# A change to a kernel

A Trainium2 kernel in raw Bass. Each change is traced through the code before it is run; then its result is given, and at the end why.

## The inputs

From the reference program:

~~~python
D_MODEL = 1024
BATCH = 1
SEQ = 128
DEPTH = 1
DEC_BATCH = 1
DEC_SEQ = 256
PAST_LEN = 128
GRID_W = 64
D_CONV = D_MODEL
D_RNN = D_MODEL
N_RNN_HEADS = 8
RNN_HEAD_DIM = D_RNN // N_RNN_HEADS
CONV_MIX_W = 3
CONV_MIX_LEFT = 1
RNN_CONV_W = 4
RNN_CONV_LEFT = 2
RG_C = 8.0
N_GROUPS = 4
EXPERTS_PER_GROUP = 8
N_EXPERTS = N_GROUPS * EXPERTS_PER_GROUP
TOP_K = 2
D_EXPERT = 512
EPS = 1e-6
D_IN = 3 * D_CONV + 2 * D_RNN + 2 * D_MODEL
IN_SPLITS = (D_CONV, 2 * D_CONV, 3 * D_CONV, 3 * D_CONV + D_RNN, 3 * D_CONV + 2 * D_RNN,
             3 * D_CONV + 2 * D_RNN + D_MODEL)
F32 = jnp.float32
kernel_name = 'hybrid_conv_rglru_hmoe_diffusion_step'
~~~

The reference program's inputs, by name, type and shape:

~~~text
x_prompt: float32 [1, 128, 1024]
x_sample: float32 [1, 256, 1024]
state_rnn: float32 [1, 1, 2, 1024]
c: float32 [1, 1024]
c_ctx: float32 [1024]
w_ada: float32 [1, 1024, 6144]
b_ada: float32 [1, 6144]
g_norm1: float32 [1, 1024]
g_norm2: float32 [1, 1024]
w_in: float32 [1, 1024, 7168]
conv_w: float32 [1, 3, 1024]
w_conv_out: float32 [1, 1024, 1024]
rnn_conv_w: float32 [1, 4, 1024]
rnn_conv_b: float32 [1, 1024]
w_gate_a: float32 [1, 2, 8, 128, 128]
b_gate_a: float32 [1, 2, 1024]
w_gate_x: float32 [1, 2, 8, 128, 128]
b_gate_x: float32 [1, 2, 1024]
lam: float32 [1, 2, 1024]
w_rnn_out: float32 [1, 1024, 1024]
w_o: float32 [1, 1024, 1024]
w_router_group: float32 [1, 1024, 4]
b_router_group: float32 [1, 4]
w_router_expert: float32 [1, 1024, 32]
b_router_expert: float32 [1, 32]
w1: float32 [1, 32, 1024, 512]
w3: float32 [1, 32, 1024, 512]
w2: float32 [1, 32, 512, 1024]
g_final: float32 [1024]
~~~

## The kernel

This version passes the check below. Parts that the changes do not touch are left out, as marked.

~~~python
from contextlib import ExitStack
import concourse.bass as bass
from concourse import mybir
F32 = mybir.dt.float32
F32R = mybir.dt.float32r
U32 = mybir.dt.uint32
I32 = mybir.dt.int32
ALU = mybir.AluOpType
ACT = mybir.ActivationFunctionType
AX_X = mybir.AxisListType.X
P = 128
EPS = 1e-6
RG_C = 8.0
GRID_W = 64
def layer_program(nc, x_prompt, x_sample, state_rnn, c, c_ctx, w_ada, b_ada, g_norm1, g_norm2, w_in,
# ... lines 16 to 18 left out
    D = w_o.shape[1]
# ... lines 20 to 22 left out
    TT = T // P
    KD = D // P
# ... lines 25 to 28 left out
    JF = FE // P
    assert NP_TOK == P and D == 1024 and FE == 512 and NS_TOK % GRID_W == 0
    CW = 512
    CT = CW // P
# ... lines 33 to 36 left out
    QUART = KD * CW // 4
    BANKS = 8
# ... lines 39 to 43 left out
    CAP = 64
    OB = 4
    OC = (T - CAP) // OB
    OT = OB * OC
    assert CAP + OT == T
# ... lines 49 to 51 left out
    CVW, RCW, RCB, BGA, BGX, LAM, NPAR = 96, 120, 152, 160, 176, 192, 208
    NPA = 96
    h2_dram = nc.dram_tensor("h2_rows", [T, D], F32).ap()
    oy_dram = nc.dram_tensor("overflow_rows", [NE * OT, D], F32).ap()
# ... lines 56 to 65 left out
    U_COL = {"b": 0, "c": D, "v": 2 * D, "xr": 3 * D, "g": 4 * D, "ma": 5 * D, "mb": 6 * D}
# ... lines 67 to 76 left out
    WO_ON = [("wo", 0, 0), ("wo", 0, 1), ("x1T", 0, 0), ("x1T", 0, 1), ("wo", 1, 0), ("route", 0), ("wo", 1, 1),
             ("rank", 0), ("x1T", 1, 0), ("x1T", 1, 1), ("wo", 2, 0), ("route", 1), ("x1T", 2, 0), ("wo", 2, 1),
             ("rank", 1), ("x1T", 2, 1), ("route", 2), ("rank", 2), ("count",), ("x0",), ("list",)]
# ... lines 80 to 96 left out
                if j > 4:
                    stream.append(("adaC", j - 1))
                chunks.append(("ada", j))
                stream.append(("adaR", j))
    stream += [("adaC", 11)]
    add_chunk("yb", 0)
    stream += [("modT",), ("rc",)]
    add_chunk("yb", 1)
    add_chunk("ya", 0)
    add_chunk("ya", 1)
    stream += [("state",)]
    NSPLIT = len(chunks)
# ... lines 109 to 114 stand in the diff
    N1 = len(chunks)
    PAIRS = NE // 2
    assert len(N_OF) == len(stream) and N1 % SLOTS == 0 and NQ % SUBS == 0
    with ExitStack() as ctx:
        def sb(name, shape, dt=F32):
            return ctx.enter_context(nc.sbuf_tensor(name, shape, dt))
        def sem(name):
            return ctx.enter_context(nc.semaphore(name))
        CHUNK = 4 * KD * CW
        HALF = P // 2
        assert CAP == HALF
        TROWS = 80
        XW, ZW = KD * HALF, JF * HALF
# ... lines 128 to 131 left out
        sizes = {name: -(-size // 32) * 32 for name, size in sizes.items()}
        arena = sb("arena", [P, sum(sizes.values()) // 4])
        base, at = {}, nc.sbuf_base - sum(sizes.values())
        for name, size in sizes.items():
# ... lines 136 to 139 left out
        ring = over("ring", "ring", [P, SLOTS, KD * CW])
        gate_w = over("gate_w", "gw", [P, KD * CW])
        cp = over("cp", "cp", [P, 2 * 4 * CG])
        h_hl = over("h_hl", "ra", [P, 2, KD, T], F32R)
        mod_sb = over("mod_sb", "gw", [P, 3, 2, D])
        x_T = over("x_T", "ra", [P, KD, HALF])
        zT_buf = over("zT_buf", "ra", [P, ZW], offset=4 * XW)
        slot5 = over("slot5", "ra", [P, KD * CW], offset=MHL)
# ... lines 148 to 154 left out
        slot6 = over("slot6", "lru", [P, KD * CW], offset=4 * KD * T)
        slot7 = over("slot7", "lru", [P, KD * CW], offset=4 * KD * T + CHUNK)
        row_junk = over("row_junk", "lru", [P, D], offset=4 * KD * T + 2 * CHUNK)
        assert 4 * KD * T + 2 * CHUNK + 4 * D <= sizes["lru"] + sizes["sub"]
        oh = sb("oh", [P, 2 * TT * 2 * NE + TT * NE + TT * 2 * 2 * CAP])
        pT = sb("pT", [P, NPAR])
        ident = sb("ident", [P, P])
        ones = sb("ones", [P, P])
        before = sb("before", [P, P])
# ... lines 164 to 166 left out
        assert TT * CAP <= 32 * KD
# ... lines 168 to 181 left out
        rank = sb("rank", [P, TT, 2])
        wts = sb("wts", [P, TT, 2])
        slot_f = sb("slot_f", [P, TT, 2])
        lists = sb("lists", [CAP, NE], U32)
        slot_token = sb("slot_token", [P, NE])
        slot_weight = sb("slot_weight", [CAP, NE])
        token_col = sb("token_col", [P, 4])
        weight_col = sb("weight_col", [CAP, 4])
        idx = [sb(f"idx{s}", [CAP, 1], U32) for s in range(2)]
# ... lines 191 to 193 left out
        bank = [ctx.enter_context(nc.psum_tensor(f"bank{i}", [P, 512], F32)) for i in range(BANKS)]
        x_in_rows = xcy[:, 0:TT * D].rearrange("p (t d) -> p t d", t=TT)
# ... lines 196 to 200 left out
        rank_oh = oh[:, 2 * n_oh + TT * NE:2 * n_oh + TT * NE + TT * 2 * 2 * CAP]\
            .rearrange("p (t k c r) -> p t k c r", t=TT, k=2, c=2)
        sel = cvec[:, :, :].rearrange("p k n -> p (k n)")[:, 0:TT * CAP].rearrange("p (t c) -> p t c", t=TT)
        x1_gained = cp[:, 2 * D:3 * D]
# ... lines 205 to 216 left out
        xs = lru[:, 0:TT * D].rearrange("p (t d) -> p t d", t=TT)
        junk = lru[:, TT * D:TT * D + D]
# ... lines 219 to 222 left out
        G2 = cp[:, 0:2 * D].rearrange("p (c d) -> p c d", c=2)
        gfin = cp[:, 2 * D:3 * D]
        gtmp = xrp[:, :, 0:T]
        xrp_f = xrp[:, :, :].rearrange("p b t -> p (b t)")
        wo_tmp = xrp_f[:, 0:CW]
        par_rows = xrp_f[:, 0:2 * P].rearrange("p (j n) -> p j n", j=2)
        ABUF = 4
        arow = xcy[:, 0:ABUF * CW].rearrange("p (s n) -> p s n", s=ABUF)
        arow_late = oh[:, 0:CW]
        mod_rows = xrp_f[0:2 * 4 * KD, CW:CW + P]
        st_sb = xrp_f[0:16, CW + P:CW + 2 * P]
        le = xrp_f[:, CW:CW + TT * NE].rearrange("p (t e) -> p t e", t=TT)
        rank_m = xrp_f[:, 0:2 * NE].rearrange("p (k e) -> p k e", k=2)
        h2 = xcy[:, 0:2 * D].rearrange("p (b d) -> p b d", b=2)
        x1T = xcy[:, 2 * D:3 * D].rearrange("p (k t) -> p k t", k=KD)
        xg = xcy[:, 0:2 * D].rearrange("p (b d) -> p b d", b=2)
        y_hl = over("y_hl", "lru", [P, 2, CW], F32R)
        y_gated = lru[:, D:D + 3 * CW].rearrange("p (b n) -> p b n", b=3)
        last_gated = xcy[:, 0:4 * CW].rearrange("p (b n) -> p b n", b=4)
        token_oh = [over(f"token_oh{s}", "xrp", [P, T], F32R, offset=4 * T * s) for s in range(2)]
        assert 2 * T <= 2 * (TG + 3) and D + 3 * CW + FE <= KD * T
        sil = lru[0:CAP, D + 3 * CW:D + 3 * CW + FE]
        z_rows = xcy[:, 2 * D:2 * D + FE]
        z = z_rows[0:CAP, :].rearrange("t (j p) -> t p j", j=JF)
# ... lines 247 to 251 left out
        oy = slot5[:, 2048:2048 + D]
        olist_f = slot5[0:OC, 2048 + D:2048 + D + OB * NE].bitcast(U32)
        olist = olist_f.rearrange("p (b e) -> p b e", b=OB)
        yg = ring[:, 0:TT, :].rearrange("p b (k d) -> p b k d", k=KD * CW // D)
        o_rows = ring[:, 3, 0:TT * D].rearrange("p (b d) -> p b d", b=TT)
        o_junk = ring[:, 3, TT * D:(TT + 1) * D]
# ... lines 258 to 262 left out
        tile_done = sem("tile_done")
        bank_free = [sem(f"bank_free{s}") for s in range(BANKS)]
# ... lines 265 to 291 left out
        c_ready = sem("c_ready")
        conv_done = sem("conv_done")
        hg_ready = sem("hg_ready")
        merged_ready = sem("merged_ready")
        selectors = sem("selectors")
        gain_ready = sem("norm2_gain_ready")
        mod_out = sem("modulation_out")
        mod_in = [sem(f"modulation_in{v}") for v in range(4)]
        gfin_in = sem("g_final_in")
        state_out = sem("state_out")
        x1_ready = sem("x1_ready")
        h2_ready = sem("h2_ready")
# ... lines 304 to 309 stand in the diff
        both_ready = sem("both_ready")
        wr_ready = sem("router_times_gain")
        places_ready = sem("places_ready")
        step_p = sem("gpsimd_step")
        onehots_ready = sem("onehots_ready")
        weights_ready = sem("weighted_picks_ready")
        weights_done = sem("slot_weights_summed")
        slot_weights = sem("slot_weights_ready")
        token_cols = sem("token_columns")
        weight_cols = sem("weight_columns")
        bias_in = sem("router_bias_in")
        flag_ready = sem("flag_ready")
        idx_ready = sem("idx_ready")
        gathers_begun = sem("gathers_begun")
        xg_in = [sem(f"xg_in{s}") for s in range(2)]
        xg_used = sem("xg_transposed")
        xT_a = sem("x_blocks_by_scalar")
        xT_v = sem("x_blocks_by_vector")
# ... lines 328 to 368 left out
        def wait_tile(eng, name):
            eng.wait_ge(tile_done, N_OF[name] + 1)
        def wait_read(eng, name):
            n = N_OF[name]
            eng.wait_ge(bank_free[n % BANKS], n // BANKS + 1)
# ... lines 374 to 390 left out
        def write_lo(eng, q, done):
            src, pair = quarter(q)
            eng.wait_ge(hi_ready, q + 1)
            eng.tensor_tensor(pair[:, 1], src, pair[:, 0].bitcast(F32), ALU.subtract).then_inc(done, 1)
# ... lines 395 to 401 left out
                    wait_split(eng, SUBS - 1)
                wait_split(eng, 4 * SPLIT.index(n) + 3)
            else:
                wait_tile(eng, ("wo", TT - 1, chunks[n][1]))
        def chunk_src(kind, half):
            if kind == "ada":
                return ada_v[:, :, CW * half:CW * (half + 1)]
            if kind in U_COL:
                a = U_COL[kind] + CW * half
                return win_v[:, :, a:a + CW]
            src = {"ya": wco_v, "yb": wro_v, "wo": wo_v}[kind]
            return src[:, :, CW * half:CW * (half + 1)]
        def slot_k(n):
            return ring[:, n % SLOTS, :].rearrange("p (k n) -> p k n", k=KD)
        SPREAD = (3, 5, 7)
        moe_slots = [ring[:, 0, :], ring[:, 1, :], slot5[:, :], slot7[:, :], slot6[:, :], ring[:, 2, :], ring[:, 3, :],
                     gate_w[:, :]]
        moe_landed = [landed[0], landed[1], landed[4], landed[7], landed[6], landed[2], landed[3], landed[5]]
        IN_RING = (0, 1, 5, 6)
        assert NE % LAP == 0 and 3 * LAP % MSLOTS == 0
        def moe_slot(s, w):
            return (3 * s + w) % MSLOTS
        def wait_weights(eng, i, s, w):
            n = moe_slot(s, w)
            before_moe = N1 // SLOTS if n in IN_RING else 0
            eng.wait_ge(moe_landed[n], 16 * (i * (3 * LAP // MSLOTS) + (3 * s + w) // MSLOTS + 1 + before_moe))
        @block.sync
        def _(eng):
            def rows_of(dst, src, sem_):
                eng.dma_start(dst, src).then_inc(sem_, 16)
# ... lines 432 to 443 left out
            for n, (kind, half) in enumerate(chunks):
# ... lines 445 to 449 left out
                if n == 6:
                    for x, src in enumerate((w_gate_a, w_gate_x)):
# ... lines 452 to 504 left out
            with eng.If(most > CAP):
# ... lines 506 to 519 left out
        def _(eng):
            eng.memset(ident[:, :], 0.0).then_inc(consts, 1)
            eng.memset(ones[:, :], 1.0).then_inc(consts, 1)
            eng.wait_ge(consts, 2)
            eng.affine_select(out=ident[:, :], in_=ident[:, :], compare_op=ALU.not_equal, fill=1.0,
# ... lines 525 to 531 left out
            def gather(e, s):
# ... lines 533 to 535 left out
                eng.indirect_dma_start(out=xg[0:CAP, s, :], out_offset=None, in_=h2_dram[:, :],
                                       in_offset=bass.IndirectOffsetOnAxis(ap=idx[s][:, 0:1], axis=0),
                                       bounds_check=T - 1, oob_is_err=False).then_inc(xg_in[s], 16)
# ... lines 539 to 549 left out
            def times_gain(t, half):
                cols = slice(half * CW, (half + 1) * CW)
# ... lines 552 to 556 left out
            def token_rows(t):
# ... lines 558 to 560 left out
                eng.tensor_scalar(r[:, 50:52], r[:, 46:48], float(NE // 2), float(CAP - 1), ALU.is_ge, ALU.mult)
                then(eng.tensor_scalar(r[:, 52:54], r[:, 52:54], -1.0, None, ALU.add))
                for k in range(2):
                    eng.tensor_scalar(rank_oh[:, t, k, :, :], iota[:, 0:CAP].unsqueeze(1).to_broadcast([P, 2, CAP]),
# ... lines 565 to 574 left out
            wait_read(eng, ("yb", KD - 1))
            eng.wait_ge(mod_in[2], 16)
            times_gain(0, 0)
            times_gain(0, 1)
            times_gain(1, 0)
            token_rows(0)
            times_gain(1, 1)
            times_gain(2, 0)
            token_rows(1)
            times_gain(2, 1)
            token_rows(2)
            wait_read(eng, ("list",))
            eng.wait_ge(flag_ready, 1)
# ... lines 588 to 607 stand in the diff
                    weight_column(i * 4 + s, s)
            eng.wait_ge(added, 6 * (NE - 1))
            for b in range(2, 4):
                eng.wait_ge(gated, 6 * (NE - 1) + b + 1)
                rows = x_rows[:, b // 2, (b % 2) * CW:(b % 2 + 1) * CW]
                eng.tensor_tensor(rows, rows, last_gated[:, b - 2, :], ALU.add).then_inc(added_last, 1)
            eng.wait_ge(flag_ready, 1)
            most = eng.value_load(flag[0:1, 0:1], min_val=0, max_val=T)
            with eng.If(most > CAP):
                eng.wait_ge(o_list, 1)
                with eng.Fori(0, NE) as e:
                    eng.wait_ge(o_end, e + 1)
                    for b in range(OB):
# ... lines 621 to 639 left out
        def _(eng):
            def open_tile(name):
                n = N_OF[name]
                if n >= BANKS:
                    eng.wait_ge(bank_free[n % BANKS], n // BANKS)
                return bank[n % BANKS]
            def transpose_params(j):
                rows = (NPA, NPAR - NPA)[j]
                ps = open_tile(("par", j))
                eng.wait_ge(params_in[j], 16 * (7 if j == 0 else 6))
                eng.transpose(ps[:, 0:rows], par_rows[0:rows, j, :], ident[0:rows, 0:rows])\
                    .then_inc(tile_done, 1)
            def transpose_x(k):
                ps = open_tile(("xT", k))
                eng.wait_ge(xs_ready, TT)
                for t in range(TT):
                    mm = eng.transpose(ps[:, t * P:(t + 1) * P], xs[:, t, k * P:(k + 1) * P], ident[:, :])
                mm.then_inc(tile_done, 1)
            def ada_rows(j):
# ... lines 659 to 665 left out
                mm.then_inc(tile_done, 1)
            def ada_columns(j):
                ps = open_tile(("adaC", j))
                rows = arow[:, j, :] if j < 4 else arow_late
                eng.wait_ge(selectors, 1)
                wait_read(eng, ("adaR", j))
                for m in range(CT):
                    mm = eng.matmul(ps[:, 2 * m:2 * m + 2], rows[:, m * P:(m + 1) * P], selc[:, :],
                                    start=True, stop=True)
                mm.then_inc(tile_done, 1)
            def transpose_mod():
# ... lines 677 to 680 left out
                eng.transpose(ps[0:2 * 4 * KD, 0:P], mod2[:, :, :, :].rearrange("p c v k -> p (c v k)"), ident[:, :])\
                    .then_inc(tile_done, 1)
            def router_constants():
# ... lines 684 to 691 left out
                mm.then_inc(tile_done, 1)
            def first_project(kind, x):
# ... lines 694 to 702 left out
                for m in range(SUBS):
# ... lines 704 to 707 left out
                    mm.then_inc(tile_done, 1)
                project(kind, 0, x, range(SUBS, CT))
            def project(kind, half, x, ms=range(CT), ready=None):
                for m in ms:
                    ps = open_tile((kind, CT * half + m))
                    q = quarter_of(kind, CT * half + m)
                    _, pair = quarter(q)
                    wait_split(eng, q)
                    for k in range(KD):
                        if ready is not None and m == 0:
# ... lines 718 to 722 left out
                    mm.then_inc(tile_done, 1)
            def gates(b):
                for h in (2 * b, 2 * b + 1):
                    eng.wait_ge(xc_ready, h + 1)
                    for d in range(2):
                        for x in range(2):
                            ps = open_tile(("gate", h, d, x))
                            eng.matmul(ps[:, 0:TG], gw[:, x, d, h, :], xc[:, h, :],
                                       start=True, stop=True).then_inc(tile_done, 1)
# ... lines 732 to 735 left out
            for n, item in enumerate(W_IN):
# ... lines 737 to 759 left out
            eng.transpose(ps[0:16, 0:P], stc[:, :], ident[:, :]).then_inc(tile_done, 1)
            def out_rows(t, half, between=()):
# ... lines 762 to 772 left out
                mm.then_inc(tile_done, 1)
            def transpose_x1(t, half):
                ps = open_tile(("x1T", t, half))
                eng.wait_ge(x1_ready, 2 * t + half + 1)
                for m in range(4):
                    k = 4 * half + m
                    mm = eng.transpose(ps[:, m * P:(m + 1) * P], x_rows[:, t, k * P:(k + 1) * P], ident[:, :])
                mm.then_inc(tile_done, 1)
            def route(t):
                ps = open_tile(("route", t))
                eng.wait_ge(wr_ready, 2)
                for k in range(KD):
                    if k % 4 == 0:
                        wait_read(eng, ("x1T", t, k // 4))
# ... lines 787 to 804 stand in the diff
                for u in range(t):
                    eng.matmul(ps[:, 0:NE], ones[:, :], both[:, u, :], start=(u == 0), stop=False)
                eng.matmul(ps[:, 0:NE], before[:, :], both[:, t, :], start=(t == 0), stop=True)\
                    .then_inc(tile_done, 1)
            def count_tokens():
                ps = open_tile(("count",))
                for t in range(TT):
                    mm = eng.matmul(ps[:, 0:NE], ones[:, :], both[:, t, :], start=(t == 0),
                                    stop=(t == TT - 1))
                mm.then_inc(tile_done, 1)
            def list_tokens(ts):
                ps = bank[N_OF[("list",)] % BANKS]
                if ts[0] == 0:
                    open_tile(("list",))
                eng.wait_ge(onehots_ready, ts[-1] + 1)
                eng.wait_ge(places_ready, ts[-1] + 1)
                for t in ts:
                    for k in range(2):
                        mm = eng.matmul(ps[:, 0:NE], rank_oh[:, t, k, :, :].rearrange("p c r -> p (c r)"), tok_oh[:, t, k, :],
                                        start=(t == 0 and k == 0), stop=(t == TT - 1 and k == 1))
                if ts[-1] == TT - 1:
                    mm.then_inc(tile_done, 1)
            def out_with_transposes(t, half, *blocks):
                out_rows(t, half, [("x1T", *b) for b in blocks])
            tile_work = {"x1T": transpose_x1}
            out_rows(0, 0)
            out_rows(0, 1)
            out_with_transposes(1, 0, (0, 0), (0, 1))
            route(0)
            out_rows(1, 1)
            rank_tokens(0)
            out_with_transposes(2, 0, (1, 0), (1, 1))
# ... lines 837 to 858 stand in the diff
                    mm = eng.transpose(bank[b][:, m * P:m * P + TROWS], rows[0:TROWS, k, :], ident[0:TROWS, 0:TROWS])
                mm.then_inc(xg_used, 1)
            def sum_weights():
                eng.wait_ge(weights_ready, TT)
                for t in range(TT):
                    for k in range(2):
                        mm = eng.matmul(bank[7][0:CAP, 0:NE], rank_oh[:, t, k, 0, :], pick[:, t, k, :],
                                        start=(t == 0 and k == 0), stop=(t == TT - 1 and k == 1))
                mm.then_inc(weights_done, 1)
            def spread(i, s, e, bs):
                eng.wait_ge(y_lo_done, e + 1)
                eng.wait_ge(onehot_ready, e + 1)
                for b in bs:
                    t, half = b // 2, b % 2
                    if not (isinstance(i, int) and i == 0 and s == 0 and b < 3):
                        eng.wait_ge(gated, e * 6 + (b - 2))
                    elif b == 2:
                        eng.wait_ge(slot_weights, 1)
                    eng.matmul(bank[SPREAD[b % 3]][:, :], token_oh[s % 2][:, t * P:(t + 1) * P], y_hl[:, half, :],
# ... lines 878 to 885 stand in the diff
                w1_k, w3_k = (moe_slots[moe_slot(s, w)].rearrange("p (k n) -> p k n", k=KD) for w in range(2))
                ps = bank[2]
# ... lines 888 to 895 stand in the diff
            def z_times(i, s, e, first):
                eng.wait_ge(zT_in, e + 1)
                if not first:
                    eng.wait_ge(y_lo_done, e)
                wait_weights(eng, i, s, 2)
                w = moe_slots[moe_slot(s, 2)].rearrange("p (j n) -> p j n", j=JF)
                ps = bank[4]
                for j in range(JF):
                    eng.matmul(ps[0:HALF, :], zT_buf[:, j * HALF:(j + 1) * HALF], w[:, j, 0:CW],
                               start=(j == 0), stop=(j == JF - 1))
                    mm = eng.matmul(ps[HALF:P, :], zT_buf[:, j * HALF:(j + 1) * HALF], w[:, j, CW:D],
                                    start=(j == 0), stop=(j == JF - 1))
                mm.then_inc(y_done, 1)
            def transpose_z(e):
                eng.wait_ge(z_ready, e + 1)
                rows = z_rows.rearrange("t (j p) -> t j p", j=JF)
                for j in range(JF):
                    mm = eng.transpose(bank[6][:, j * P:j * P + TROWS], rows[0:TROWS, j, :], ident[0:TROWS, 0:TROWS])
                mm.then_inc(zT_done, 1)
            def expert(i, s, last=False):
                e = i * LAP + s
                first = isinstance(i, int) and i == 0 and s == 0
# ... lines 918 to 924 stand in the diff
                if not last and not first:
                    transpose_rows(e + 1, 1 - s % 2, 16 * (i * (LAP // 2) + (s + 1) // 2 + (1 - s % 2)))
                spread_before(range(3, 6))
                transpose_z(e)
                z_times(i, s, e, first)
# ... lines 930 to 935 stand in the diff
                for s in range(LAP):
                    expert(i, s)
            for s in range(LAP):
                expert(NE // LAP - 1, s, last=(s == LAP - 1))
            spread(NE // LAP - 1, LAP - 1, NE - 1, range(6))
            eng.wait_ge(flag_ready, 1)
            most = eng.value_load(flag[0:1, 0:1], min_val=0, max_val=T)
            with eng.If(most > CAP):
                eng.wait_ge(added, 6 * NE - 2)
                eng.wait_ge(added_last, 2)
                for b in range(OB):
                    for t in range(TT):
                        for k in range(2):
                            eng.wait_ge(o_onehot, (b * TT + t) * 2 + k + 1)
                            mm = eng.matmul(bank[0][0:OC, b * NE:(b + 1) * NE],
# ... lines 951 to 954 left out
                with eng.Fori(0, NE) as e:
                    eng.wait_ge(o_xg_in, e * (16 * OB) + 16 * OB)
                    for b in range(OB):
                        rows = oxg[0:OC, b, :].rearrange("t (p k) -> t k p", k=KD)
                        eng.wait_ge(o_xgT, e * (2 * OB) + 2 * b + 1)
                        for k in range(KD):
                            mm = eng.transpose(bank[k // 4][:, (k % 4) * OC:(k % 4 + 1) * OC],
                                               rows[:, k, :], ident[0:OC, 0:OC])
# ... lines 963 to 966 left out
                    for j in range(JF):
                        eng.wait_ge(o_z, e * JF + j + 1)
                        for m in range(2):
                            w = ring[:, m, :].rearrange("p (k n) -> p k n", k=KD)
                            for k in range(KD):
                                mm = eng.matmul(bank[2 + m][:, 0:OT], w[:, k, j * P:(j + 1) * P],
# ... lines 973 to 977 left out
                    for b in range(OB):
                        eng.wait_ge(o_y, e * (2 * OB) + 2 * b + 1)
                        for half in range(2):
                            for j in range(JF):
                                mm = eng.matmul(bank[4 + half][0:OC, :], oz[:, j, b * OC:(b + 1) * OC],
# ... lines 983 to 986 left out
        def _(eng):
# ... lines 988 to 992 left out
            def tile(name):
                n = N_OF[name]
                eng.wait_ge(tile_done, n + 1)
                return bank[n % BANKS], bank_free[n % BANKS]
            fed = [0]
            def feed(last_q):
                while fed[0] <= min(last_q, NQ - 1):
# ... lines 1000 to 1004 left out
                    eng.activation(pair[:, 0], src, ACT.Copy).then_inc(hi_ready, 1)
                    fed[0] += 1
            def ada_copy(j):
# ... lines 1008 to 1015 left out
                eng.activation(dst, ps[:, :], ACT.Copy).then_inc(free, 1)
# ... lines 1017 to 1042 left out
            for name, number in START[2:]:
                if name == "xT":
                    ps, free = tile(("xT", number))
                    eng.activation(xTr[:, number, :], ps[:, 0:T], ACT.Copy).then_inc(free, 1)
# ... lines 1047 to 1049 left out
            for k in range(KD):
                eng.wait_ge(h_whole, k + 1)
                eng.activation(h_hl[:, 0, k, :], xTr[:, k, :], ACT.Copy).then_inc(act_hi, 1)
# ... lines 1053 to 1055 left out
            def copy_xr(h):
# ... lines 1057 to 1059 left out
                eng.activation(xrp[:, h % 2, 2:2 + NP_TOK], ps[:, 0:NP_TOK], ACT.Copy)
                eng.activation(xrp[:, h % 2, 2 + S0:2 + TG], ps[:, NP_TOK:T], ACT.Copy)\
                    .then_inc(free, 1)
                feed_behind("xr", h)
            def gate_sigmoids(b):
                if b >= 1:
                    eng.wait_ge(batch_done, b)
                for h in (2 * b, 2 * b + 1):
                    for d in range(2):
                        for x, (dst, bias) in enumerate(((r_b, BGA), (i_b, BGX))):
# ... lines 1070 to 1073 left out
            def gate_exps(b):
                for h in (2 * b, 2 * b + 1):
                    for d in range(2):
                        for x in range(2):
                            n = N_OF[("gate", h, d, x)]
                            eng.wait_ge(bank_free[n % BANKS], n // BANKS + 1)
# ... lines 1080 to 1094 left out
            def copy_c(half):
                for m in range(CT):
# ... lines 1097 to 1099 left out
                    eng.activation(cpad[:, m, 1:1 + NP_TOK], ps[:, 0:NP_TOK], ACT.Copy)
                    eng.activation(cpad[:, m, 2 + NP_TOK:].rearrange("p (r q) -> p r q", r=ROWS)[:, :, 0:GRID_W],
                                   ps[:, NP_TOK:T].rearrange("p (r q) -> p r q", r=ROWS), ACT.Copy)\
# ... lines 1103 to 1158 left out
            for kind, dst in (("ma", SA), ("mb", SB)):
                for k in range(KD):
# ... lines 1161 to 1165 left out
                    if kind == "mb":
                        eng.wait_ge(hg_ready, KD)
                        eng.activation(hs_hl[:, 0, k, :], hs[:, k, :], ACT.Copy).then_inc(act_hi, 1)
# ... lines 1169 to 1171 left out
            for k in range(KD):
                feed_behind("yb", k)
                if k == CT - 1:
                    ps, free = tile(("modT",))
                    eng.activation(mod_rows, ps[0:2 * 4 * KD, 0:P], ACT.Copy).then_inc(free, 1)
                    wait_read(eng, ("modT",))
                    eng.dma_start(mod_dram[:, :], mod_rows).then_inc(mod_out, 16)
                if k == 2:
                    for kk in range(KD):
                        wait_read(eng, ("b", kk))
                        eng.activation(h_hl[:, 0, kk, :], ya_in[:, kk, :], ACT.Copy).then_inc(act_hi, 1)
# ... lines 1183 to 1186 left out
            eng.activation(st_sb, ps[0:16, 0:P], ACT.Copy).then_inc(free, 1)
# ... lines 1188 to 1190 left out
            def x1_copy(t, half):
                ps, free = tile(("x1T", t, half))
                if half == 0 and t >= 1:
                    wait_tile(eng, ("route", t - 1))
                eng.activation(x1T[:, 4 * half:4 * half + 4, :].rearrange("p k t -> p (k t)"),
                               ps[:, :], ACT.Copy).then_inc(free, 1)
# ... lines 1197 to 1204 left out
            def store(t):
                eng.wait_ge(h2_ready, t + 1)
                eng.dma_start(h2_dram[t * P:(t + 1) * P, :], h2[:, t % 2, :]).then_inc(h2_out[t], 16)
# ... lines 1208 to 1212 left out
            square(0)
            root(0)
            x1_copy(0, 0)
            x1_copy(0, 1)
            square(1)
            root(1)
            store(0)
            x1_copy(1, 0)
            x1_copy(1, 1)
            store(1)
            x1_copy(2, 0)
            square(2)
# ... lines 1225 to 1238 stand in the diff
                eng.wait_ge(zT_done, e + 1)
                eng.activation(zT_buf[:, :].rearrange("p (j t) -> p j t", j=JF),
                               bank[6][:, :].rearrange("p (j t) -> p j t", j=JF)[:, :, 0:HALF], ACT.Copy)\
                    .then_inc(zT_in, 1)
            def y_hi(i, s, e):
                eng.wait_ge(y_done, e + 1)
                if not (isinstance(i, int) and i == 0 and s == 0):
                    eng.wait_ge(spread_done, e * 6)
                for half in range(2):
                    rows = slice(half * HALF, (half + 1) * HALF)
                    eng.activation(y_hl[rows, half, :], bank[4][rows, :], ACT.Copy).then_inc(y_hi_done, 1)
            def expert(i, s, last=False):
# ... lines 1251 to 1254 left out
                eng.activation(sil, bank[2][HALF:P, :], ACT.Silu).then_inc(silu_done, 1)
                first = isinstance(i, int) and i == 0 and s == 0
                if not last and not first:
# ... lines 1258 to 1260 left out
                if first:
# ... lines 1262 to 1271 left out
            with eng.If(most > CAP):
                with eng.Fori(0, NE) as e:
                    for b in range(OB):
                        eng.wait_ge(o_trans, e * OB + b + 1)
                        eng.activation(oxgT[:, 0:4, b * OC:(b + 1) * OC],
                                       bank[0][:, 0:4 * OC].rearrange("p (k t) -> p k t", k=4),
                                       ACT.Copy).then_inc(o_xgT, 1)
                    for j in range(JF):
                        eng.wait_ge(o_prod, e * (2 * JF) + 2 * j + 1)
                        eng.wait_ge(o_z, e * JF + j + 1)
                        eng.activation(osil, bank[2][:, 0:OT], ACT.Silu).then_inc(o_silu, 1)
                    for b in range(OB):
                        eng.wait_ge(o_down, e * OB + b + 1)
                        eng.activation(oy[0:OC, 0:512], bank[4][0:OC, :], ACT.Copy).then_inc(o_y, 1)
# ... lines 1286 to 1305 left out
        def _(eng):
# ... lines 1307 to 1311 left out
            def tile(name):
                n = N_OF[name]
                eng.wait_ge(tile_done, n + 1)
                return bank[n % BANKS], bank_free[n % BANKS]
# ... lines 1316 to 1318 left out
            def copy_params():
                for j, (a, b) in enumerate(((0, NPA), (NPA, NPAR))):
# ... lines 1321 to 1323 left out
            def mean_square(norm, sl):
                eng.tensor_scalar(stat[:, norm, 1, sl], stat[:, norm, 0, sl], 1.0 / D, EPS,
# ... lines 1326 to 1337 left out
            eng.reduce_sum(selc[:, :], ident[:, :].rearrange("p (g r) -> p r g", g=4)[:, 0:2, :], AX_X)\
# ... lines 1339 to 1365 left out
            def split_lo(x_hl, x, k, count, done):
                eng.wait_ge(act_hi, count)
                eng.tensor_tensor(x_hl[:, 1, k, :], x[:, k, :], x_hl[:, 0, k, :].bitcast(F32), ALU.subtract)\
                    .then_inc(done, 1)
            for k in range(KD + 1):
                if k < KD:
                    wait_read(eng, ("xT", k))
                    for cnd, (a, b) in enumerate(((0, NP_TOK), (NP_TOK, T))):
# ... lines 1374 to 1411 left out
            def gate_inputs(b):
                for h in (2 * b, 2 * b + 1):
                    for d in range(2):
                        n = N_OF[("gate", h, d, 1)]
                        eng.wait_ge(bank_free[n % BANKS], n // BANKS + 1)
# ... lines 1417 to 1442 left out
            def conv_grid(half):
                for m in range(CT):
                    k = CT * half + m
                    n = N_OF[("c", k)]
                    eng.wait_ge(bank_free[n % BANKS], n // BANKS + 1)
# ... lines 1448 to 1453 left out
                    eng.wait_ge(free, N_OF[("v", k)] // BANKS + 1)
# ... lines 1455 to 1479 left out
            def times_gelu(half):
                for m in range(CT):
                    k = CT * half + m
                    n = N_OF[("g", k)]
                    eng.wait_ge(bank_free[n % BANKS], n // BANKS + 1)
# ... lines 1485 to 1548 left out
            def residual(t, half):
                cnd = 0 if t == 0 else 1
                cols = slice(half * CW, (half + 1) * CW)
# ... lines 1552 to 1555 left out
                eng.wait_ge(free, N_OF[("wo", t, half)] // BANKS + 1)
# ... lines 1557 to 1563 left out
            def norm2(t):
                cnd = 0 if t == 0 else 1
                eng.wait_ge(x1_gain, 2 * t + 2)
                if t >= 2:
                    eng.wait_ge(h2_out[t - 2], 16)
                    eng.wait_ge(x0_used, t - 1)
                eng.scalar_tensor_tensor(out=h2[:, t % 2, :], in0=x1_gained,
                                         scalar=stat[:, 1, 0, t:t + 1], in1=B2[:, cnd, :],
                                         op0=ALU.mult, op1=ALU.add).then_inc(h2_ready, 1)
            def choose(t):
                r, u = rt[:, t, :], rti[:, t, :]
                cnd = 0 if t == 0 else 1
                ps, free = tile(("route", t))
# ... lines 1577 to 1581 left out
                wait_read(eng, ("route", t))
# ... lines 1583 to 1601 left out
            def weights(t):
                r = rt[:, t, :]
                eng.wait_ge(texp_ready, t + 1)
                then(eng.tensor_scalar(r[:, 48:49], r[:, 34:35], 1.0, None, ALU.add))
                then(eng.tensor_tensor(r[:, 49:50], r[:, 48:49], r[:, 33:34], ALU.mult))
                then(eng.reciprocal(wts[:, t, 0:1], r[:, 49:50]))
                then(eng.tensor_tensor(wts[:, t, 1:2], wts[:, t, 0:1], r[:, 34:35], ALU.mult))
                for k in range(2):
                    last = eng.tensor_scalar(pick[:, t, k, :], pick[:, t, k, :], wts[:, t, k:k + 1], None, ALU.mult)
                last.then_inc(weights_ready, 1)
            def place(t):
                ps, free = tile(("rank", t))
# ... lines 1614 to 1619 stand in the diff
                ins.then_inc(free, 1)
                wait_read(eng, ("rank", t))
                then(eng.reduce_sum(rank[:, t, :], rank_m[:, :, :], AX_X))
                eng.wait_ge(places_ready, t + 1)
                for k in range(2):
                    last = eng.tensor_scalar(rank_oh[:, t, k, :, :], rank_oh[:, t, k, :, :], rank[:, t, k:k + 1],
                                             None, ALU.is_equal)
                last.then_inc(onehots_ready, 1)
            for v in range(3):
                eng.wait_ge(mod_in[v], 16)
            eng.wait_ge(x_again, 32)
            eng.wait_ge(consts, 6)
            residual(0, 0)
# ... lines 1633 to 1645 left out
            residual(2, 1)
            place(1)
            mean(2)
            over_root(2)
            choose(2)
            norm2(2)
            place(2)
            ps, free = tile(("count",))
            eng.reduce_max(cmax[:, :], ps[:, 0:NE], AX_X).then_inc(free, 1)
            wait_read(eng, ("count",))
            eng.tensor_copy(flag[:, :], cmax[:, :]).then_inc(flag_ready, 1)
            ps, free = tile(("list",))
# ... lines 1658 to 1664 stand in the diff
                eng.wait_ge(token_cols, e + 1)
                if not (isinstance(e, int) and e < 2):
                    eng.wait_ge(spread_done, e * 6 - 6)
                eng.tensor_scalar(token_oh[s % 2][:, :], iota[:, :], token_col[:, s % 4:s % 4 + 1], None, ALU.is_equal)\
                    .then_inc(onehot_ready, 1)
            def y_lo(e):
                for half in range(2):
                    rows, others = (slice(h * HALF, (h + 1) * HALF) for h in (half, 1 - half))
                    eng.wait_ge(y_hi_done, e * 2 + half + 1)
                    last = eng.tensor_tensor(y_hl[others, half, :], bank[4][rows, :], y_hl[rows, half, :].bitcast(F32),
                                             ALU.subtract)
                last.then_inc(y_lo_done, 1)
            def add_spread(i, s, e, bs):
                def gate(b):
# ... lines 1679 to 1682 left out
                    eng.tensor_tensor(y_gated[:, b % 3, :], bank[SPREAD[b % 3]][:, :],
                                      G2[:, 0 if t == 0 else 1, half * CW:(half + 1) * CW], ALU.mult).then_inc(gated, 1)
                def add(b):
# ... lines 1686 to 1689 left out
                    rows = x_rows[:, t, half * CW:(half + 1) * CW]
                    eng.tensor_tensor(rows, rows, y_gated[:, b % 3, :], ALU.add).then_inc(added, 1)
# ... lines 1692 to 1695 left out
            def expert(i, s, last=False):
                e = i * LAP + s
                first = isinstance(i, int) and i == 0 and s == 0
                if not first:
# ... lines 1700 to 1702 left out
                if not first:
                    eng.wait_ge(zT_done, e)
                eng.scalar_tensor_tensor(out=z, in0=bank[2][0:HALF, :].rearrange("t (p j) -> t p j", j=JF),
# ... lines 1706 to 1708 left out
                if not last and not first:
                    rows_copy(e + 1)
                if not first:
# ... lines 1712 to 1714 left out
                if first:
# ... lines 1716 to 1719 left out
            eng.tensor_copy(slot_weight[:, :], bank[7][0:CAP, 0:NE]).then_inc(slot_weights, 1)
# ... lines 1721 to 1728 left out
            def gate_last(b):
# ... lines 1730 to 1734 left out
                eng.tensor_tensor(dst, bank[SPREAD[b % 3]][:, :],
                                  G2[:, 0 if t == 0 else 1, half * CW:(half + 1) * CW], ALU.mult).then_inc(gated, 1)
            def add_last(b):
# ... lines 1738 to 1741 left out
                rows = x_rows[:, t, half * CW:(half + 1) * CW]
                eng.tensor_tensor(rows, rows, part, ALU.add).then_inc(added, 1)
# ... lines 1744 to 1754 left out
            def add_experts(t, w, done, then):
# ... lines 1756 to 1759 left out
                eng.tensor_tensor(x_rows[:, t, :], x_rows[:, t, :], y0, ALU.add).then_inc(done, 1)
            eng.wait_ge(flag_ready, 1)
            most = eng.value_load(flag[0:1, 0:1], min_val=0, max_val=T)
            with eng.If(most > CAP):
                eng.wait_ge(added_last, 2)
                for b in range(OB):
                    for t in range(TT):
                        for k in range(2):
# ... lines 1768 to 1770 left out
                            eng.tensor_scalar(orank[:, b * OC:(b + 1) * OC],
                                              iota[:, CAP + b * OC:CAP + (b + 1) * OC],
                                              rank[:, t, k:k + 1], None, ALU.is_equal)\
                                .then_inc(o_onehot, 1)
                eng.wait_ge(o_table, OB * TT * 2)
                eng.tensor_scalar(olist_f, bank[0][0:OC, 0:OB * NE], float(UNUSED), None, ALU.add).then_inc(o_list, 1)
# ... lines 1777 to 1781 left out
                with eng.Fori(0, NE) as e:
                    for b in range(OB):
                        eng.wait_ge(o_xgT, e * (2 * OB) + 2 * b + 2)
                        eng.tensor_copy(oxgT[:, 4:8, b * OC:(b + 1) * OC],
                                        bank[1][:, 0:4 * OC].rearrange("p (k t) -> p k t", k=4))\
                            .then_inc(o_xgT, 1)
                    for j in range(JF):
                        eng.wait_ge(o_silu, e * JF + j + 1)
                        eng.wait_ge(o_prod, e * (2 * JF) + 2 * j + 2)
                        eng.tensor_tensor(oz[:, j, :], bank[3][:, 0:OT], osil, ALU.mult).then_inc(o_z, 1)
                    for b in range(OB):
                        eng.wait_ge(o_y, e * (2 * OB) + 2 * b + 2)
                        eng.tensor_copy(oy[0:OC, 512:D], bank[5][0:OC, :]).then_inc(o_y, 1)
# ... lines 1795 to 1799 left out
                for t in range(TT):
                    then_o(eng.tensor_scalar(oslot_f[:, t, :], rank[:, t, :], float(CAP), 0.0,
# ... lines 1802 to 1805 left out
                    then_o(eng.scalar_tensor_tensor(out=over_w[:, t, :], in0=rank[:, t, :],
                                                  scalar=float(CAP), in1=wts[:, t, :],
# ... lines 1808 to 1832 left out
def kernel(**inputs):
# ... lines 1834 to 1845 left out
    for i, shape in enumerate(outs):
# ... lines 1847 to 1850 left out
~~~

## The check

Each version is built for the chip and then run in the instruction-level simulator with its race detector on. The run must end, and the outputs must be finite and agree with the reference within bounds. A version can fail by a data race, a semaphore race, a deadlock, NaN or inf, wrong values, a read of memory that it has not written, or a refusal by the build. The simulator fills memory that was never written with NaN and refuses most reads of bytes that still belong to an earlier tile.

## Change 1, to the kernel above

~~~diff
--- before.py
+++ after.py
@@ -109,6 +109,7 @@
     chunks += [("wo", 0), ("wo", 1)]
     stream += WO_ON
     N_OF = {s: n for n, s in enumerate(stream)}
+    print({k: v % 8 for k, v in N_OF.items() if k[0] in ("rank","count","x0","list","route")})
     C_OF = {s: n for n, s in enumerate(chunks)}
     SPLIT = [n for n in range(NSPLIT) if chunks[n][0] != "ada"]
     NQ = 4 * len(SPLIT)
@@ -304,6 +305,7 @@
         x1_gain = sem("x1_times_gain")
         sel_ready = sem("first_expert_onehots")
         x0_used = sem("first_rows_used")
+        x0_copied = sem("first_rows_copied_by_scalar")
         h2_out = [sem(f"h2_out{t}") for t in range(TT)]
         tops_ready = sem("tops_ready")
         texp_ready = sem("top_exps_ready")
@@ -588,20 +590,20 @@
             for t in range(TT):
                 eng.wait_ge(h2_out[t], 16)
             token_column(0, 0)
+            eng.wait_ge(xg_used, 1)
             gather(1, 1)
             token_column(1, 1)
             eng.wait_ge(slot_weights, 1)
             for e in range(2):
                 weight_column(e, e)
             for e in range(2, 4):
-                if e >= 3:
-                    eng.wait_ge(xg_used, e - 2)
+                eng.wait_ge(xg_used, e - 1)
                 gather(e, e % 2)
                 token_column(e, e)
                 weight_column(e, e)
             with eng.Fori(1, NE // 4) as i:
                 for s in range(4):
-                    eng.wait_ge(xg_used, i * 4 + (s - 2))
+                    eng.wait_ge(xg_used, i * 4 + (s - 1))
                     gather(i * 4 + s, s % 2)
                     eng.wait_ge(z_ready, i * 4 + (s - 3))
                     token_column(i * 4 + s, s)
@@ -787,18 +789,16 @@
                     mm = eng.matmul(ps[:, 0:NG + NE], x1T[:, k, :], wr_gain[:, 0 if t == 0 else 1, k, :],
                                     start=(k == 0), stop=(k == KD - 1))
                 mm.then_inc(tile_done, 1)
-            def first_rows(t, ks=range(KD)):
+            def first_rows(t):
                 ps = bank[N_OF[("x0",)] % BANKS]
-                if t == 0 and ks[0] == 0:
+                if t == 0:
                     open_tile(("x0",))
-                rows = h2[:, t % 2, :].rearrange("t (p k) -> t k p", k=KD)
                 eng.wait_ge(sel_ready, t + 1)
                 eng.wait_ge(h2_ready, t + 1)
-                for k in ks:
-                    mm = eng.matmul(ps[:, k * HALF:(k + 1) * HALF], rows[:, k, :], sel[:, t, :],
-                                    start=(t == 0 and k == 0), stop=(t == TT - 1 and k == KD - 1))
-                if ks[-1] == KD - 1:
-                    mm.then_inc(tile_done if t == TT - 1 else x0_used, 1)
+                for half in range(2):
+                    mm = eng.matmul(ps[half * HALF:(half + 1) * HALF, :], sel[:, t, :], h2[:, t % 2, half * CW:(half + 1) * CW],
+                                    start=(t == 0), stop=(t == TT - 1))
+                mm.then_inc(tile_done if t == TT - 1 else x0_used, 1)
             def rank_tokens(t):
                 ps = open_tile(("rank", t))
                 eng.wait_ge(both_ready, t + 1)
@@ -837,22 +837,24 @@
             route(1)
             out_with_transposes(2, 1, (2, 0))
             rank_tokens(1)
-            first_rows(0, range(0, 4))
             transpose_x1(2, 1)
+            first_rows(0)
             route(2)
-            first_rows(0, range(4, KD))
             first_rows(1)
             list_tokens(range(0, 2))
             rank_tokens(2)
             count_tokens()
             first_rows(2)
-            list_tokens(range(2, 3))
             def banks_read(which):
                 for b in which:
                     uses = (len(stream) - b + BANKS - 1) // BANKS
                     eng.wait_ge(bank_free[b], uses)
             def transpose_rows(e, s, land):
-                eng.wait_ge(xg_in[s], land)
+                if land is not None:
+                    eng.wait_ge(xg_in[s], land)
+                else:
+                    eng.wait_ge(x0_copied, 1)
+                    banks_read((0, 1, N_OF[("x0",)] % BANKS))
                 rows = xg[:, s, :].rearrange("t (p k) -> t k p", k=KD)
                 for k in range(KD):
                     b, m = k // 4, k % 4
@@ -878,8 +880,8 @@
                                start=True, stop=True).then_inc(spread_done, 1)
             def hidden(i, s, e, first, between):
                 eng.wait_ge(xT_a, e + 1)
+                eng.wait_ge(xT_v, e + 1)
                 if not first:
-                    eng.wait_ge(xT_v, e)
                     eng.wait_ge(z_ready, e)
                 wait_weights(eng, i, s, 0)
                 wait_weights(eng, i, s, 1)
@@ -888,8 +890,6 @@
                 for k in range(KD):
                     if k == 3:
                         between()
-                    if first and k == 4:
-                        banks_read((N_OF[("x0",)] % BANKS,))
                     eng.matmul(ps[HALF:P, :], x_T[:, k, :], w1_k[:, k, :], start=(k == 0), stop=(k == KD - 1))
                     mm = eng.matmul(ps[0:HALF, :], x_T[:, k, :], w3_k[:, k, :], start=(k == 0), stop=(k == KD - 1))
                 mm.then_inc(h13_done, 1)
@@ -918,7 +918,7 @@
                 def spread_before(bs):
                     if not first:
                         spread(i if s else i - 1, (s - 1) % LAP, e - 1, bs)
-                hidden(i, s, e, first, lambda: spread_before(range(3)))
+                hidden(i, s, e, first, (lambda: list_tokens(range(2, 3))) if first else (lambda: spread_before(range(3))))
                 if first:
                     banks_read(range(BANKS))
                     sum_weights()
@@ -930,6 +930,7 @@
                 if first:
                     transpose_rows(1, 1, 16)
             banks_read((2,))
+            transpose_rows(0, 1, None)
             for s in range(LAP):
                 expert(0, s)
             with eng.Fori(1, NE // LAP - 1) as i:
@@ -1225,14 +1226,16 @@
             x1_copy(2, 1)
             root(2)
             store(2)
-            ps, free = tile(("x0",))
-            for half, done in enumerate((xT_a, free)):
-                eng.activation(x_T[:, 4 * half:4 * half + 4, :].rearrange("p k t -> p (k t)"),
-                               ps[:, 4 * HALF * half:4 * HALF * (half + 1)], ACT.Copy).then_inc(done, 1)
+            ps, _ = tile(("x0",))
+            eng.wait_ge(h2_out[1], 16)
+            eng.activation(xg[0:CAP, 1, 0:CW], ps[0:HALF, :], ACT.Copy).then_inc(x0_copied, 1)
+            eng.wait_ge(xg_used, 1)
+            eng.activation(x_T[:, 0:4, :], bank[0][:, :].rearrange("p (m t) -> p m t", m=4)[:, :, 0:HALF], ACT.Copy)\
+                .then_inc(xT_a, 1)
             for t in range(TT):
                 top_exps(t)
             def rows_copy(e):
-                eng.wait_ge(xg_used, e)
+                eng.wait_ge(xg_used, e + 1)
                 eng.activation(x_T[:, 0:4, :], bank[0][:, :].rearrange("p (m t) -> p m t", m=4)[:, :, 0:HALF], ACT.Copy)\
                     .then_inc(xT_a, 1)
             def zT_copy(e):
@@ -1614,6 +1617,13 @@
                 then(eng.tensor_copy(rt[:, t, 55:56], ps[:, 0:1]))
                 eng.tensor_scalar(sel[:, t, :], iota[:, 0:CAP], rt[:, t, 55:56], both[:, t, 0:1],
                                   ALU.is_equal, ALU.mult).then_inc(sel_ready, 1)
+                if t == TT - 1:
+                    ps0, free0 = tile(("x0",))
+                    eng.wait_ge(h2_out[1], 16)
+                    eng.tensor_copy(xg[0:CAP, 1, CW:D], ps0[HALF:P, :]).then_inc(free0, 1)
+                    eng.wait_ge(xg_used, 1)
+                    eng.tensor_copy(x_T[:, 4:8, :], bank[1][:, :].rearrange("p (m t) -> p m t", m=4)[:, :, 0:HALF])\
+                        .then_inc(xT_v, 1)
                 eng.wait_ge(x1_ready, 4 if t == 0 else 2 * TT)
                 for k in range(2):
                     ins = eng.tensor_tensor(rank_m[:, k, :], ps[:, 0:NE], pick[:, t, k, :], ALU.mult)
@@ -1658,7 +1668,7 @@
             eng.tensor_scalar(slot_token[:, :], ps[:, 0:NE], float(UNUSED), None, ALU.add)
             eng.tensor_scalar(lists[:, :], ps[0:CAP, 0:NE], float(UNUSED), None, ALU.add).then_inc(free, 1)
             def rows_copy(e):
-                eng.wait_ge(xg_used, e)
+                eng.wait_ge(xg_used, e + 1)
                 eng.tensor_copy(x_T[:, 4:8, :], bank[1][:, :].rearrange("p (m t) -> p m t", m=4)[:, :, 0:HALF])\
                     .then_inc(xT_v, 1)
             def token_onehot(e, s):
~~~

### Trace

1. The hunks, in order.
 - A `print` of bank numbers is added after `N_OF`. It emits nothing for the chip.
 - A semaphore `x0_copied` is added.
 - GpSimd: `wait_ge(xg_used, 1)` is added before `gather(1, 1)`, and the later waits rise by one (`e - 1`, `s - 1`).
 - PE `first_rows`: 8 transposing matmuls become 2 row matmuls per t, into partitions 0:64 and 64:128 of the x0 bank.
 - PE order: `first_rows(0)` is whole and follows `transpose_x1(2, 1)`; `list_tokens(range(2, 3))` leaves the tail.
 - PE `transpose_rows`: with `land=None` it waits `x0_copied` and `banks_read((0, 1, x0 bank))`.
 - PE `hidden`: waits `xT_v` at e + 1 and loses the mid-loop x0 wait; for the first expert `between` is `list_tokens(range(2, 3))`.
 - PE: `transpose_rows(0, 1, None)` is added after `banks_read((2,))`.
 - ScalarE: copies half of x0 to `xg[0:64, 1, 0:512]`, waits `xg_used` 1, copies bank 0 to `x_T`.
 - VectorE `place(2)`: copies the other half, frees x0, waits `xg_used` 1, copies bank 1 to `x_T`.
 - Both `rows_copy` waits become `e + 1`.

2. `first_rows`: `sel[:, t, :]` is [128, 64] stationary, and `h2[:, t % 2, half * CW:(half + 1) * CW]` is [128, 512] moving. Each output is 64 partitions by 512 fp32, one bank. Do the two open groups clear each other? The Trainium skill's PSUM page makes `first_mm` clear a bank by the written quadrants; partitions 0-63 and 64-127 are different quadrants, so the groups are independent. Closed.

3. Does `first_rows(0)` have its inputs in the new position? `sel_ready` 1 comes from `place(0)`, and `h2_ready` 1 from `norm2(0)`. `norm2(2)` waits `x0_used` at 1, which `first_rows(0)` gives before `route(2)`. `first_rows(2)` waits `sel_ready` 3, set in `place(2)` before its new waits. `place(2)` needs rank 2, issued earlier on PE. The x0 tile therefore completes.

4. The copies into `xg`. `xg` and `h2` are the same bytes of `xcy`. Slot 1 holds the rows of t = 1. Their readers are `first_rows(1)`, on PE before x0's `tile_done`, and the store, covered by `h2_out[1]` at 16 on both engines. The transpose takes TROWS = 80 rows: 0-63 are copied, and 64-79 still hold finite h2 rows of the same view. No unwritten byte is read. VectorE moves partitions 64:128 to 0:64, both quadrant-aligned starts. The PE wait on `x0_copied` covers ScalarE, and the x0 bank's `bank_free` covers VectorE's copy through `free0`.

5. Now the wait in the added call. `banks_read` computes `uses = (len(stream) - b + BANKS - 1) // BANKS` and waits `bank_free[b]` for that number, meaning every stream tile that lands on bank b has been read. Which tiles are last on banks 0 and 1? Tiles named by the printed code:
 - `par`: 2; `xT`: 8.
 - `adaR`: 12; `adaC`: 12.
 - The seven kinds of `U_COL`, 8 each: 56.
 - `gate`, 8 heads by 2 by 2: 32.
 - `yb` and `ya`: 16.
 - `modT`, `rc`, `state`: 3.
 - `WO_ON`: 21.
 The sum is 2 + 8 + 24 + 56 + 32 + 16 + 3 + 21 = 162. Some lines that build `stream` are left out, so the total rests on each named tile being listed once, which `assert len(N_OF) == len(stream)` supports.

6. With 162, `list` is n = 161 on bank 1, `x0` is 160 on bank 0, `count` 159 on bank 7, `rank 2` 158 on bank 6, `route 2` 157 on bank 5, `x1T(2,1)` 156 on bank 4, `rank 1` 155 on bank 3 and `wo(2,1)` 154 on bank 2. A cross-check: the passing code gates the first expert's matmuls only on `banks_read((2,))`, and bank 2 is then the one whose last tile is the oldest of the final eight. That agrees with the total.

7. Bank 1: `uses = (162 - 1 + 7) // 8 = 21`. The 21st free is for tile 161, since 161 // 8 + 1 = 21. The only increment for `list` is VectorE's `eng.tensor_scalar(lists[:, :], ps[0:CAP, 0:NE], ...).then_inc(free, 1)`, after `tile(("list",))`, which waits `tile_done` 162. Who gives that 162nd increment?

8. `list_tokens(ts)` increments only `if ts[-1] == TT - 1`, in the call `list_tokens(range(2, 3))`. That call now runs from `hidden` at k == 3 of expert 0. PE's order is `first_rows(2)`, `banks_read((2,))`, `transpose_rows(0, 1, None)`, `expert(0, 0)`. PE waits inside `transpose_rows` for `bank_free[1] >= 21`, while the matmul that enables it stands later in its own stream. `tile_done` stays at 161.

9. Can another increment fill bank 1? Its earlier tiles 1, 9, ..., 153 give one each, 20 in total. VectorE cannot help either: in `place(2)` it frees x0, then stands at `eng.wait_ge(xg_used, 1)`, which is incremented only after the transposes PE has not begun. Even beyond that, `onehots_ready` 3, needed by `list_tokens(range(2, 3))`, comes later in `place(2)`. The cycle is PE on `bank_free[1]`, VectorE on `xg_used`. ScalarE also stops on `xg_used` 1, and GpSimd at `wait_read(eng, ("list",))`.

10. Remaining places. `xg_used` counts are consistent: transposition e gives e + 1, matching `rows_copy`. GpSimd's `i * 4 + (s - 1)` waits for transposition of expert i*4 + s - 2, the previous holder of that slot. `xT_v` at e + 1 has one increment per expert, the first from `place(2)`. Were the bank wait absent, the bank 1 transposes would meet the open partial sum of `list`, but execution does not reach them.

11. Weighing: the operands, the has_written groups and the `xg` copies close. The bank wait of step 7 fails on every schedule, as PE waits for a read of a tile that it produces only afterwards. The one dependence on left-out lines is the tile total of 162, supported by the bank 2 cross-check. The forecast is a deadlock before the first expert.

Verdict before the run: it deadlocks (chance of passing: 9 in 100).

### Result

The version deadlocked.

~~~text
DeadlockException: Deadlock detected!
simulate(): machine quiescent with 21 timeline(s) still parked — deadlock:
  core 0 I-172: parked on SemWait { wait: SyncWait { sync_type: semaphore, id: 192, ant_name: Some("hidden_products"), wait_mode: sem_ge_imm, wait_value: Some(1), wait_reg: None }, receive_overhead_ns: 0 }
  core 0 I-3215: parked on SemWait { wait: SyncWait { sync_type: semaphore, id: 114, ant_name: Some("bank_free1"), wait_mode: sem_ge_imm, wait_value: Some(21), wait_reg: None }, receive_overhead_ns: 12 }
  core 0 I-551: parked on SemWait { wait: SyncWait { sync_type: semaphore, id: 114, ant_name: Some("bank_free1"), wait_mode: sem_ge_imm, wait_value: Some(21), wait_reg: None }, receive_overhead_ns: 8 }
  core 0 I-5718: parked on SemWait { wait: SyncWait { sync_type: semaphore, id: 189, ant_name: Some("xg_transposed"), wait_mode: sem_ge_imm, wait_value: Some(1), wait_reg: None }, receive_overhead_ns: 8 }
  core 0 I-6922: parked on SemWait { wait: SyncWait { sync_type: semaphore, id: 189, ant_name: Some("xg_transposed"), wait_mode: sem_ge_imm, wait_value: Some(1), wait_reg: None }, receive_overhead_ns: 7 }
[cut]
~~~

## Trying a fix

Steps 7 to 9 already found this fault: `bank_free1` at 21 is the read of `list`, whose last matmuls PE issues only inside `hidden`. The two waits on `xg_transposed` at 1 fit the ScalarE copy and VectorE's in `place(2)`, so `onehots_ready` 3 is held back too. The repair here moves both the matmuls and VectorE's wait.

~~~diff
--- before.py
+++ after.py
@@ -846,4 +846,5 @@
             count_tokens()
             first_rows(2)
+            list_tokens(range(2, 3))
             def banks_read(which):
                 for b in which:
@@ -919,5 +920,5 @@
                     if not first:
                         spread(i if s else i - 1, (s - 1) % LAP, e - 1, bs)
-                hidden(i, s, e, first, (lambda: list_tokens(range(2, 3))) if first else (lambda: spread_before(range(3))))
+                hidden(i, s, e, first, lambda: spread_before(range(3)))
                 if first:
                     banks_read(range(BANKS))
@@ -1622,7 +1623,4 @@
                     eng.wait_ge(h2_out[1], 16)
                     eng.tensor_copy(xg[0:CAP, 1, CW:D], ps0[HALF:P, :]).then_inc(free0, 1)
-                    eng.wait_ge(xg_used, 1)
-                    eng.tensor_copy(x_T[:, 4:8, :], bank[1][:, :].rearrange("p (m t) -> p m t", m=4)[:, :, 0:HALF])\
-                        .then_inc(xT_v, 1)
                 eng.wait_ge(x1_ready, 4 if t == 0 else 2 * TT)
                 for k in range(2):
@@ -1672,4 +1670,5 @@
                 eng.tensor_copy(x_T[:, 4:8, :], bank[1][:, :].rearrange("p (m t) -> p m t", m=4)[:, :, 0:HALF])\
                     .then_inc(xT_v, 1)
+            rows_copy(0)
             def token_onehot(e, s):
                 eng.wait_ge(token_cols, e + 1)
~~~

VectorE now frees x0, gives `onehots_ready` 3 and reads `list` before it waits for `xg_used` 1. PE finishes `list` first, so `bank_free[1]` reaches 21 and the transposes meet no open sum. `xT_v` keeps one increment per expert, since `rows_copy(0)` replaces the moved copy. The risks are left-out waits, such as one of VectorE on `texp_ready` before the list read, and a race hidden so far in the new x0 copies into `xg`. Chance of passing: 77 in 100.

The patched version passed the check.

The pass confirms that PE can finish `list` and VectorE can read it before the first transposition (not run on a chip). The patch cures the fault. It gives up the overlap that the change sought: the third token block's list matmuls no longer stand inside `hidden`, and the first transposes and both `x_T` copies now come after the `list` read. No hunk was tested alone, and the unused `print` remains.

## Why change 1 failed

The rule comes from the code: a wait cannot be met by work queued behind it on its own engine, nor by work that another engine has queued behind a wait that only work after the first wait can meet. Before the change, `list_tokens(range(2, 3))` stood ahead of every use of bank 1 for the experts, and `place(2)` had no wait on `xg_used`.

A chip would hang too (not run): the Trainium skill's hang-debugging page lists unsatisfiable semaphore waits as a cause of kernel hangs.

The trace in hindsight. The forecast was right. Steps 7 and 8 decided it. One statement in step 6 is false: the passing code does not gate the first expert's matmuls only on `banks_read((2,))`, since the diff removes `if first and k == 4:` with `banks_read((N_OF[("x0",)] % BANKS,))` from that same loop. Those matmuls write `bank[2]` whatever the total is, so the cross-check is weak, but the verdict does not rest on it. Step 5's total of 162 rested on left-out lines that build `stream`. PE's count for bank 1 alone would fit totals from 162 to 169. The message shows a second wait on `bank_free1` at 21, which fits GpSimd's `wait_read(eng, ("list",))`. Read so, it puts `list`, the last entry of `stream`, at n = 161 and the total at 162. The claim in step 10 that bank 1's transposes would meet the open sum was not run: the patched version keeps the bank wait and closes the sum before it.

To carry over. When a producer is moved later in an engine's stream, or a wait is added or moved ahead of one, find for each wait affected, on any engine and helper calls such as `banks_read` included, the last increment that it needs. Check that its producer is not queued behind that wait, nor, on another engine, behind a wait that only work after the first wait can meet.
